# A change to a kernel

A Trainium2 kernel in Tile. Each change is traced through the code before it is run; then its result is given, and at the end why.

## The reference

~~~python
import jax, jax.numpy as jnp
from jax import lax
import numpy as np
D_MODEL = 1024
BATCH = 1
SEQ = 1024
DEPTH = 1
D_RNN = D_MODEL
RG_HEADS = 4
RG_BLOCK = D_RNN // RG_HEADS
RG_C = 8.0
CONV4_WIDTH = 4
D_CONV = D_MODEL
CONV3_WIDTH = 3
D_FF = ((8 * D_MODEL + 3 * 256 - 1) // (3 * 256)) * 256
PLE_DIM = 256
EPS = 1e-6
IN_SPLITS = (D_RNN, D_RNN, D_CONV, D_CONV, D_CONV, D_MODEL, D_MODEL)
W_IN = sum(IN_SPLITS)
IN_OFFSETS = tuple(int(v) for v in np.cumsum(IN_SPLITS)[:-1])
kernel_name = "hybrid_rglru_shortconv_block"
def rmsnorm(x, g):
    xf = x.astype(jnp.float32)
    y = xf * lax.rsqrt(jnp.mean(xf * xf, axis=-1, keepdims=True) + EPS)
    return (y * g.astype(jnp.float32)).astype(x.dtype)
def causal_depthwise_conv(x, w):
    k_w = w.shape[0]
    t = x.shape[1]
    xp = jnp.pad(x, ((0, 0), (k_w - 1, 0), (0, 0)))
    y = xp[:, 0:t] * w[0]
    for k in range(1, k_w):
        y = y + xp[:, k:k + t] * w[k]
    return y
def block_diag_linear(x, w, b):
    bsz, t, _ = x.shape
    xh = x.reshape(bsz, t, RG_HEADS, RG_BLOCK)
    y = jnp.einsum("bthi,hij->bthj", xh, w) + b
    return y.reshape(bsz, t, RG_HEADS * RG_BLOCK)
def rg_lru(x, w_r, b_r, w_i, b_i, lam):
    r = jax.nn.sigmoid(block_diag_linear(x, w_r, b_r).astype(jnp.float32))
    i = jax.nn.sigmoid(block_diag_linear(x, w_i, b_i).astype(jnp.float32))
    log_a = -RG_C * r * jax.nn.softplus(-lam.astype(jnp.float32))
    a = jnp.exp(log_a)
    mult = jnp.sqrt(-jnp.expm1(2.0 * log_a))
    u = mult * (i * x.astype(jnp.float32))
    def step(h, au):
        a_t, u_t = au
        h = a_t * h + u_t
        return h, h
    h0 = jnp.zeros((x.shape[0], x.shape[2]), jnp.float32)
    _, hs = lax.scan(step, h0, (jnp.swapaxes(a, 0, 1), jnp.swapaxes(u, 0, 1)))
    return jnp.swapaxes(hs, 0, 1).astype(x.dtype)
def hybrid_layer(x, p_i, g_mix, w_in, conv4_w, conv4_b, w_rg_r, b_rg_r, w_rg_i, b_rg_i,
                 lru_lambda, conv3_w, w_out, g_ffn, w_gate_up, w_down, g_ple, w_ple_gate, w_ple):
    h = rmsnorm(x, g_mix)
    z = h @ w_in
    rnn_x, rnn_y, conv_b, conv_c, conv_x, gate_rnn, gate_conv = jnp.split(z, IN_OFFSETS, axis=-1)
    rnn_x = causal_depthwise_conv(rnn_x, conv4_w) + conv4_b
    y_rnn = jax.nn.gelu(rnn_y) * rg_lru(rnn_x, w_rg_r, b_rg_r, w_rg_i, b_rg_i, lru_lambda)
    y_conv = conv_b * causal_depthwise_conv(conv_c * conv_x, conv3_w)
    merged = jax.nn.sigmoid(gate_rnn) * y_rnn + jax.nn.sigmoid(gate_conv) * y_conv
    x = x + merged @ w_out
    h = rmsnorm(x, g_ffn)
    g, u = jnp.split(h @ w_gate_up, 2, axis=-1)
    x = x + (jax.nn.silu(g) * u) @ w_down
    gate = jax.nn.sigmoid(rmsnorm(x, g_ple) @ w_ple_gate)
    x = x + gate * (p_i @ w_ple)
    return x
def setup_inputs(seed: int = 0) -> dict:
    key = jax.random.key(seed)
    ks = jax.random.split(key, 20)
    def nrm(k, shape, fan_in):
        return jax.random.normal(k, shape, jnp.float32) * (fan_in ** -0.5)
    def gain(k, shape):
        return 1.0 + 0.05 * jax.random.normal(k, shape, jnp.float32)
    def bias(k, shape):
        return 0.02 * jax.random.normal(k, shape, jnp.float32)
    x = jax.random.normal(ks[0], (BATCH, SEQ, D_MODEL), jnp.float32)
    p = jax.random.normal(ks[1], (DEPTH, BATCH, SEQ, PLE_DIM), jnp.float32)
    g_mix = gain(ks[2], (DEPTH, D_MODEL))
    w_in = nrm(ks[3], (DEPTH, D_MODEL, W_IN), D_MODEL)
    conv4_w = nrm(ks[4], (DEPTH, CONV4_WIDTH, D_RNN), CONV4_WIDTH)
    conv4_b = bias(ks[5], (DEPTH, D_RNN))
    w_rg_r = nrm(ks[6], (DEPTH, RG_HEADS, RG_BLOCK, RG_BLOCK), RG_BLOCK)
    b_rg_r = bias(ks[7], (DEPTH, RG_HEADS, RG_BLOCK))
    w_rg_i = nrm(ks[8], (DEPTH, RG_HEADS, RG_BLOCK, RG_BLOCK), RG_BLOCK)
    b_rg_i = bias(ks[9], (DEPTH, RG_HEADS, RG_BLOCK))
    a_c = jax.random.uniform(ks[10], (DEPTH, D_RNN), jnp.float32, minval=0.9, maxval=0.999)
    a0 = a_c ** (1.0 / RG_C)
    lru_lambda = jnp.log(a0) - jnp.log1p(-a0)
    conv3_w = nrm(ks[11], (DEPTH, CONV3_WIDTH, D_CONV), CONV3_WIDTH)
    w_out = nrm(ks[12], (DEPTH, D_MODEL, D_MODEL), D_MODEL)
    g_ffn = gain(ks[13], (DEPTH, D_MODEL))
    w_gate_up = nrm(ks[14], (DEPTH, D_MODEL, 2 * D_FF), D_MODEL)
    w_down = nrm(ks[15], (DEPTH, D_FF, D_MODEL), D_FF)
    g_ple = gain(ks[16], (DEPTH, D_MODEL))
    w_ple_gate = nrm(ks[17], (DEPTH, D_MODEL, D_MODEL), D_MODEL)
    w_ple = nrm(ks[18], (DEPTH, PLE_DIM, D_MODEL), PLE_DIM)
    g_final = gain(ks[19], (D_MODEL,))
    return {"x": x, "p": p, "g_mix": g_mix, "w_in": w_in, "conv4_w": conv4_w,
            "conv4_b": conv4_b, "w_rg_r": w_rg_r, "b_rg_r": b_rg_r, "w_rg_i": w_rg_i,
            "b_rg_i": b_rg_i, "lru_lambda": lru_lambda, "conv3_w": conv3_w, "w_out": w_out,
            "g_ffn": g_ffn, "w_gate_up": w_gate_up, "w_down": w_down, "g_ple": g_ple,
            "w_ple_gate": w_ple_gate, "w_ple": w_ple, "g_final": g_final}
def reference(x, p, g_mix, w_in, conv4_w, conv4_b, w_rg_r, b_rg_r, w_rg_i, b_rg_i,
              lru_lambda, conv3_w, w_out, g_ffn, w_gate_up, w_down, g_ple, w_ple_gate,
              w_ple, g_final):
    for i in range(DEPTH):
        x = hybrid_layer(x, p[i], g_mix[i], w_in[i], conv4_w[i], conv4_b[i], w_rg_r[i],
                         b_rg_r[i], w_rg_i[i], b_rg_i[i], lru_lambda[i], conv3_w[i], w_out[i],
                         g_ffn[i], w_gate_up[i], w_down[i], g_ple[i], w_ple_gate[i], w_ple[i])
    return rmsnorm(x, g_final)
_drawn_inputs = setup_inputs
def setup_inputs(seed=0):
    import zlib
    import numpy as np
    out = dict(_drawn_inputs(seed))
    spreads = {}
    factors = {'b_rg_r': 62.554, 'b_rg_i': 38.711, 'g_ple': 7.587}
    for name, (base, spread) in spreads.items():
        noise = np.random.default_rng([zlib.crc32(name.encode()), seed]).standard_normal(out[name].shape)
        drawn = base * np.exp(spread * noise) if base else spread * noise
        out[name] = __import__('jax').numpy.asarray(drawn.astype(out[name].dtype))
    for name, factor in factors.items():
        out[name] = (out[name] * factor).astype(out[name].dtype)
    return out
~~~

## The kernel

This version passes the check below. Parts that the changes do not touch are left out, as marked.

~~~python
from contextlib import ExitStack, nullcontext
import numpy as np
import concourse.bass as bass
import concourse.tile as tile
from concourse import mybir
from concourse.masks import make_identity
from concourse._compat import with_exitstack
F32 = mybir.dt.float32
F32R = mybir.dt.float32r
BF16 = mybir.dt.bfloat16
AF = mybir.ActivationFunctionType
ALU = mybir.AluOpType
P = 128
T = 1024
D = 1024
H = 512
DFF = 2816
NF = DFF // P
EPS = 1e-6
LEAD = 4
C_W4, C_B4, C_BR, C_BI, C_LAM, C_W3, C_GM, C_GF, C_GP, NCST = 0, 32, 40, 48, 56, 64, 88, 96, 104, 112
RX, RY, CB, CC, CX, GR, GC = range(7)
# ... lines 23 to 25 left out
def kernel_body(ctx, tc, x, pT, w_in, w_gu, w_rg, w_out, w_down, w_pg, w_ple, cst, g_fin, out):
    nc = tc.nc
    def pool(st, name, bufs):
        return st.enter_context(tc.tile_pool(name=name, bufs=bufs, reuse_waits="tile"))
    cp = ctx.enter_context(tc.tile_pool(name="cp", bufs=1))
    ops = ctx.enter_context(tc.tile_pool(name="ops", bufs=7))
    sm = ctx.enter_context(tc.tile_pool(name="sm", bufs=2))
    pp = ctx.enter_context(tc.tile_pool(name="pp", bufs=8, space=bass.MemoryType.PSUM))
    m_d = tc.dram_tile([D, T], F32, name="m_d")
    act_d = tc.dram_tile([DFF, T], F32, name="act_d")
# ... lines 36 to 38 left out
    def bank(name):
        return pp.tile([P, H], F32, tag="ps", name=name)
    def sooner(n):
        return tc.high_priority(offset=n) if n else nullcontext()
    ident = cp.tile([P, P], F32, name="ident")
    make_identity(nc, ident)
    cs = cp.tile([P, NCST], F32, name="cs")
    negc = cp.tile([P, 8], F32, name="negc")
    posc = cp.tile([P, 8], F32, name="posc")
    def col(c):
        return cs[:, c:c + 1]
    def split(hi, lo, src):
        nc.scalar.copy(hi, src)
        nc.vector.tensor_sub(lo, src, hi.bitcast(F32))
    def op_of(pieces, name):
        t = ops.tile([P, 2, 4, H], F32R, tag="op", name=name)
        k = 0
        for q in pieces:
            n = q.shape[1]
            split(t[:, 0, k:k + n], t[:, 1, k:k + n], q)
            k += n
        return t
    def each(fn, out, a, b):
        for o, i, j in zip(out, a, b):
            fn(o, i, j)
        return out
    add, sub = nc.vector.tensor_add, nc.vector.tensor_sub
    def halves(t, nk=4):
        return [t[:, 0:2], t[:, 2:nk]]
    def mm(ps, lhs, rhs, first, last, start):
        for n, (i, j) in enumerate(((1, 0), (0, 1), (0, 0))):
            nc.tensor.matmul(ps, lhs(i), rhs(j), start=start and first and n == 0,
                             stop=last and n == 2, skip_group_check=not start)
    def squares(ss, n, piece, jp):
        junk = jp.tile([P, D], BF16, tag="junk", name="junk", bufs=1)
        nc.scalar.activation(junk[:, :piece.shape[1]], piece, AF.Square, accum_out=ss[:, n:n + 1])
    def rstd(ss, nb):
        parts = ss.shape[1] // nb
        v = sm.tile([P, nb], F32, name="rv")
        if parts == 2:
            add(v, ss[:, 0:nb], ss[:, nb:2 * nb])
            ss = v
        nc.vector.tensor_scalar(out=v, in0=ss, scalar1=1.0 / D, scalar2=EPS, op0=ALU.mult, op1=ALU.add)
        s = sm.tile([P, nb], F32, name="rs")
        nc.scalar.sqrt(s, v)
        y = sm.tile([P, nb], F32, name="ry")
        nc.vector.reciprocal(y, s)
        t = sm.tile([P, nb], F32, name="rt")
        nc.vector.tensor_mul(t, y, y)
        nc.vector.tensor_mul(t, t, v)
        nc.vector.tensor_scalar(out=t, in0=t, scalar1=-0.5, scalar2=1.5, op0=ALU.mult, op1=ALU.add)
        z = sm.tile([P, nb], F32, name="rz")
        nc.vector.tensor_mul(z, y, t)
        return z
    def norm_half(xt, ss, gc, piece, spread):
        y = rstd(ss, 4)
        for b in range(4):
            if spread:
                nc.vector.tensor_scalar_mul(xt[b], xt[b], y[:, b:b + 1])
            else:
                nc.scalar.activation(xt[b], xt[b], AF.Copy, scale=y[:, b:b + 1])
        quarters = []
        for kh in range(2):
            q = [piece(), piece()]
            for k in range(4):
                kk = 4 * kh + k
                ps = bank("tp")
                for b in range(4):
                    nc.tensor.transpose(ps[:, b * P:(b + 1) * P], xt[b][:, kk * P:(kk + 1) * P], ident)
                dst = q[k // 2][:, k % 2]
                if spread and k % 2:
                    nc.vector.tensor_scalar_mul(dst, ps, col(gc + kk))
                else:
                    nc.scalar.activation(dst, ps, AF.Copy, scale=col(gc + kk))
            quarters.append(q)
        return quarters
    def right_operands(r11, r21, half1):
        o = [op_of(r11, "b11"), op_of(r21, "b21")]
        r12, r22 = half1()
        o.append(op_of(each(sub, r11, r12, r11), "t1"))
        o.append(op_of(each(sub, r11, r22, r11), "t2"))
        o.append(op_of(r22, "b22"))
# ... lines 121 to 178 stand in the diff
            sub(t[:, 1], s, t[:, 0].bitcast(F32))
            return t
# ... lines 181 to 199 stand in the diff
            w = ready[3][n]
            advance(n + 1)
            if i == 1:
                ps = X[q] = bank("X")
            elif i == 2:
                ps = bank("Z")
            elif i == 5:
# ... lines 207 to 213 stand in the diff
            if i == 1:
                s1[q] = keep(ps, "s1")
            elif i == 2:
                take(q)(0, 0, ps, s1.pop(q))
            elif i == 5:
                p5[q] = keep(ps, "p5")
            elif i == 6:
                u2[q] = keep(ps, "u2")
            elif i == 3:
                take(q)(0, 1, ps, u2.pop(q))
            elif i == 7:
                take(q)(1, 1, ps, p5.pop(q))
            else:
# ... lines 227 to 232 stand in the diff
                return op_of(a[0, 0], "a11"), op_of(b[0, 0], "b11")
            if i == 2:
                return op_of(a[0, 1], "a12"), op_of(b[1, 0], "b21")
            if i == 5:
                each(add, s1, a[1, 0], a[1, 1])
                each(sub, b[0, 0], b[0, 1], b[0, 0])
                return op_of(s1, "s1"), op_of(b[0, 0], "t1")
            if i == 6:
                each(sub, a[1, 0], a[0, 0], a[1, 0])
                each(sub, a[0, 0], s1, a[0, 0])
                each(sub, b[0, 0], b[1, 1], b[0, 0])
                return op_of(a[0, 0], "s2"), op_of(b[0, 0], "t2")
            if i == 3:
                each(sub, a[0, 1], a[0, 1], a[0, 0])
                return op_of(a[0, 1], "s4"), op_of(b[1, 1], "b22")
            if i == 7:
                each(sub, b[0, 1], b[1, 1], b[0, 1])
                return op_of(a[1, 0], "s3"), op_of(b[0, 1], "t3")
            each(sub, b[1, 0], b[1, 0], b[0, 0])
            return op_of(a[1, 1], "a22"), op_of(b[1, 0], "t4")
        order = (1, 2, 5, 6, 3, 7, 4)
        gives = {1: (0, 0), 2: (0, 0), 5: (1, 1), 6: (0, 1), 3: (0, 1), 7: (1, 1), 4: (1, 0)}
        queue = [prep(1), prep(2)]
        X = [bank("X") for _ in range(4)]
        Y = None
        for n, i in enumerate(order):
            ao, bo = queue.pop(0)
            if 0 < n < 5:
                queue.append(prep(order[n + 2]))
            if i == 2:
                banks = [bank("Z") for _ in range(4)]
            elif i == 5:
                banks = Y = [bank("Y") for _ in range(4)]
            else:
                banks = Y if i == 3 else X
            for tb in range(4):
                for k in range(nk):
                    mm(banks[tb], lambda s: ao[:, s, k, tb * P:(tb + 1) * P], lambda s: bo[:, s, k, :],
                       k == 0, k == nk - 1, i in (1, 2, 5))
                with tc.high_priority(offset=100):
                    acc(gives[i][0] * 4 + tb, gives[i][1], banks[tb])
            after(i)
            if i == 1:
                mid()
                queue.append(prep(5))
    def load(pieces, src, r0, c0):
        for q in pieces:
            n = q.shape[1]
            nc.sync.dma_start(out=q, in_=src[r0:r0 + n * P, c0:c0 + H].rearrange("(k p) t -> p k t", p=P))
            r0 += n * P
    class Frame:
        def __init__(self, st, name, nq):
            self.pq = pool(st, name + "q", nq)
            self.pb = pool(st, name + "b", 4)
            self.pa = pool(st, name + "a", 4)
            self.pr = pool(st, name + "r", 4)
            self.pj = pool(st, name + "j", 1)
        def q(self, name, nk=4):
            return halves(self.pq.tile([P, 4, H], F32, tag="q", name=name), nk)
        def xs(self, name="xt"):
            return [(self.pa if b < 4 else self.pb).tile([P, D], F32, tag="x", name=name) for b in range(8)]
        def r(self):
            return self.pr.tile([P, 2, H], F32, tag="r", name="r")
        def r_late(self):
            return self.pa.tile([P, 2, H], F32, tag="x", name="r_late")
    def x_pieces():
        for half, dh in ((0, 0), (1, 1), (0, 1), (1, 0)):
            for b in range(4 * half, 4 * half + 4):
                yield b, dh
    def load_x(src, xt, part=None):
        for b, dh in x_pieces():
            nc.sync.dma_start(out=xt[b][:, dh * H:(dh + 1) * H], in_=src[b * P:(b + 1) * P, dh * H:(dh + 1) * H])
    def stats():
        return [sm.tile([P, 8], F32, name="ss") for _ in range(2)]
    def residual(xt, ss, fr, last, store):
        def acc(b, dh, ps):
            piece = xt[b][:, dh * H:(dh + 1) * H]
            add(piece, ps, piece)
        def after(i):
            if not last:
                return
            half, dh = {3: (0, 1), 7: (1, 1), 4: (1, 0)}.get(i, (None, None))
            if half is None:
                return
            if i == 3:
                for b in range(4):
                    squares(ss[0], b, xt[b][:, 0:H], fr.pj)
                    nc.sync.dma_start(out=store[b * P:(b + 1) * P, 0:H], in_=xt[b][:, 0:H])
            for b in range(4 * half, 4 * half + 4):
                piece = xt[b][:, dh * H:(dh + 1) * H]
# ... lines 323 to 332 stand in the diff
        nc.vector.memset(warm, 1.0)
        nc.scalar.sqrt(warm, warm)
        prow, wple = fr.q("prow"), fr.q("wple")
        pl, wl = (ops.tile([P, 2, 4, H], F32R, tag="op", name=n) for n in ("o_p", "o_wple"))
        for h in range(2):
            for t, o, src in ((prow, pl, pT), (wple, wl, w_ple)):
                nc.sync.dma_start(out=t[h], in_=src[:, h * H:(h + 1) * H].rearrange("(k p) t -> p k t", p=P))
                split(o[:, 0, 2 * h:2 * h + 2], o[:, 1, 2 * h:2 * h + 2], t[h])
        xt = fr.xs()
        for b in range(8):
            nc.sync.dma_start(out=xt[b], in_=x[b * P:(b + 1) * P, :])
            if b == 0:
                nc.sync.dma_start(out=cs, in_=cst)
        ss = stats()
        def ple(dh):
            for tb in range(8):
                ps = bank("ple")
                c = (tb % 4) * P
                for k in range(2):
                    mm(ps, lambda s: pl[:, s, 2 * (tb // 4) + k, c:c + P], lambda s: wl[:, s, 2 * dh + k, :],
                       k == 0, k == 1, True)
                t = fr.pj.tile([P, H], F32, tag="peo", name="peo", bufs=2)
                nc.scalar.copy(t, ps)
                nc.sync.dma_start(out=pe_d[tb * P:(tb + 1) * P, dh * H:(dh + 1) * H], in_=t)
        ple(0)
        for b in range(4):
            squares(ss[0], b, xt[b], fr.pj)
        r11, r21 = norm_half(xt[0:4], ss[0][:, 0:4], C_GM, fr.r, True)
        ple(1)
        def half1():
            for b in range(4):
                squares(ss[1], b, xt[4 + b], fr.pj)
            return norm_half(xt[4:8], ss[1][:, 0:4], C_GM, fr.r_late, True)
# ... lines 366 to 373 stand in the diff
            return zp.tile([P, H + 4], F32, tag="z", name=name)
        def ttile(name):
            return tp.tile([P, H], F32, tag="t", name=name)
        def gathered(dst, psum, sb):
            with tc.high_priority(offset=400):
                if sb is None:
                    nc.scalar.copy(dst, psum)
                else:
                    add(dst, psum, sb)
        def halo(sec, h, blk, width):
            a, b = store[sec, h, blk, 0], store[sec, h, blk, 1]
            nc.vector.memset(a[:, 4 - width:4], 0.0)
            nc.vector.tensor_copy(b[:, 4 - width:4], a[:, H + 4 - width:H + 4])
        def both(sec, h, blk):
            return (sec, h, blk, 0) in store and (sec, h, blk, 1) in store
# ... lines 389 to 403 stand in the diff
                    xr, t = store.pop((RX, h, blk, half)), xc[blk]
# ... lines 405 to 447 stand in the diff
                    r = gates[blk, 0]
                    nc.vector.scalar_tensor_tensor(out=r, in0=squared[blk], scalar=1.0, in1=r,
                                                   op0=ALU.add, op1=ALU.mult)
                yield
                for blk in range(2):
                    nc.scalar.sqrt(gates[blk, 0], gates[blk, 0])
                yield
                for blk in range(2):
                    nc.vector.tensor_mul(xc[blk], xc[blk], gates[blk, 0])
                    hs = ztile("hs")[:, 0:H]
                    nc.vector.tensor_tensor_scan(out=hs, data0=a[blk], data1=xc[blk],
                                                 initial=0.0 if half == 0 else prev[blk][:, H - 1:H],
                                                 op0=ALU.mult, op1=ALU.add)
                    prev[blk] = hs
                    store["h", h, blk, half] = hs
                yield
        lam = cs[:, C_LAM:C_LAM + 8]
        def tiny(name):
            return sm.tile([P, 8], F32, name=name, bufs=1)
        neg, e, s, q, w = tiny("neg"), tiny("e"), tiny("s"), tiny("q"), tiny("w")
        nc.vector.tensor_scalar_mul(neg, lam, -1.0)
        nc.vector.tensor_tensor(out=w, in0=neg, in1=lam, op=ALU.max)
        nc.scalar.activation(e, w, AF.Exp, scale=-1.0)
        nc.vector.tensor_scalar_add(q, e, 2.0)
        nc.vector.reciprocal(q, q)
        nc.vector.tensor_mul(s, e, q)
        nc.vector.tensor_mul(q, s, s)
        nc.vector.memset(w, 1.0 / 19)
        for n in (17, 15, 13, 11, 9, 7, 5, 3, 1):
            nc.vector.tensor_mul(w, w, q)
            nc.vector.tensor_scalar_add(w, w, 1.0 / n)
        nc.vector.tensor_mul(w, w, s)
        nc.vector.tensor_scalar_mul(w, w, 2.0)
        nc.vector.tensor_scalar_max(neg, neg, 0.0)
# ... lines 482 to 498 stand in the diff
            return store[key]
        def gate_v(h, blk, half):
            key = h, blk, half
            if ("v", *key) not in store:
                return
            v = store["v", *key]
            for sec in (CB, GC):
                if (sec, *key) in store:
                    nc.vector.tensor_mul(v, v, store.pop((sec, *key)))
        def taker(h, sec):
            def take(blk, half, psum, sb):
                key = (h, blk, half)
                if sec in (RX, CC):
                    t = store[sec, *key] = ztile("z")
                    gathered(t[:, 4:H + 4], psum, sb)
                    if sec == RX and both(RX, h, blk):
                        halo(RX, h, blk, 3)
                        if both(RX, h, 1 - blk):
                            work.append(recurrence(h))
                    return
                t = ztile("z")[:, 0:H]
                fn = {RY: AF.Gelu_apprx_tanh, GR: AF.Sigmoid, GC: AF.Sigmoid}.get(sec)
                if fn is not None and sb is None:
                    nc.scalar.activation(t, psum, fn)
                else:
                    gathered(t, psum, sb)
                    if fn is not None:
                        later(1, lambda: nc.scalar.activation(t, t, fn))
                later(2 if fn is not None else 1, lambda: use(t, *key))
            def use(t, *key):
                h, blk, half = key
                if sec == CX:
                    c = store.pop((CC, *key))
                    nc.vector.tensor_mul(c[:, 4:H + 4], c[:, 4:H + 4], t)
                    store[CX, *key] = c
                    if both(CX, h, blk):
                        halo(CX, h, blk, 2)
                        later(1, lambda: conv3(h, blk, 0))
                        later(2, lambda: conv3(h, blk, 1))
                elif sec in (CB, GC):
                    store[sec, *key] = t
                    gate_v(*key)
                elif sec == GR:
                    hs = need(("h", *key))
                    store["g", *key] = t
                    nc.vector.tensor_mul(t, t, hs)
                else:
                    v = store.pop(("v", *key))
                    nc.vector.tensor_mul(t, t, store.pop(("g", *key)))
                    add(v, v, t)
                    r0 = (2 * h + blk) * P
                    nc.sync.dma_start(out=m_d[r0:r0 + P, half * H:(half + 1) * H], in_=v)
            return take
        def conv3(h, blk, half):
            c = 2 * h + blk
            s = store.pop((CX, h, blk, half))
            v = ztile("v")[:, 0:H]
            nc.scalar.activation(v, s[:, 4:H + 4], AF.Copy, scale=col(C_W3 + 16 + c))
            def rest():
                for k in (1, 0):
                    nc.vector.scalar_tensor_tensor(out=v, in0=s[:, k + 2:k + 2 + H], scalar=col(C_W3 + 8 * k + c),
                                                   in1=v, op0=ALU.mult, op1=ALU.add)
                store["v", h, blk, half] = v
# ... lines 562 to 569 stand in the diff
    with ExitStack() as st:
        fr = Frame(st, "p2", 5)
        r1 = raw_pair("a11b11")
        a = {(0, 0): halves(r1[:, 0])}
        b = {(0, 0): halves(r1[:, 1])}
        with tc.issue_after(loaded):
            load(a[0, 0], m_d, 0, 0)
            load(b[0, 0], w_out, 0, 0)
        a[0, 1], b[1, 0] = fr.q("a12"), fr.q("b21")
        load(a[0, 1], m_d, H, 0)
        load(b[1, 0], w_out, H, 0)
        xt = fr.xs()
        bc = raw_pair("bc")
        b[0, 1], b[1, 1] = halves(bc[:, 0]), halves(bc[:, 1])
        with tc.issue_after(loaded):
            load(b[0, 1], w_out, 0, H)
        a[1, 0], a[1, 1] = fr.q("a21"), fr.q("a22")
        load(a[1, 0], m_d, 0, H)
        load(a[1, 1], m_d, H, H)
        load_x(x, xt)
        load(b[1, 1], w_out, H, H)
        ss = stats()
        acc, after = residual(xt, ss, fr, True, x2_d)
        q_r = []
        def after2(i):
            after(i)
            if i == 3:
                q_r.extend(norm_half(xt[0:4], ss[0], C_GF, fr.r, False))
        outer(a, b, fr.q("s1"), 4, acc, after2)
        hops = right_operands(*q_r, lambda: norm_half(xt[4:8], ss[1], C_GF, fr.r_late, True))
    with ExitStack() as st:
# ... lines 601 to 606 stand in the diff
                if sb is not None:
                    t = ap.tile([P, H], F32, tag="a", name="a")
                    with tc.high_priority(offset=400):
# ... lines 610 to 622 stand in the diff
        r1 = raw_pair("a11b11")
        qs = [fr.q(n) for n in ("a12", "b21", "a21", "a22", "s1")]
        bc = raw_pair("bc")
        xt = fr.xs()
        ss = stats()
        q_r = []
        for n, (f0, nk) in enumerate(chunks):
            k = [[q[0], q[1][:, 0:nk - 2]] for q in qs]
            a = {(0, 0): halves(r1[:, 0], nk), (0, 1): k[0], (1, 0): k[2], (1, 1): k[3]}
            b = {(0, 0): halves(r1[:, 1], nk), (1, 0): k[1], (0, 1): halves(bc[:, 0], nk), (1, 1): halves(bc[:, 1], nk)}
            r0, rh = f0 * P, nk * P
            with tc.issue_after(loaded):
                load(a[0, 0], act_d, r0, 0)
                load(b[0, 0], w_down, r0, 0)
            load(a[0, 1], act_d, r0 + rh, 0)
            load(b[1, 0], w_down, r0 + rh, 0)
            with tc.issue_after(loaded):
                load(b[0, 1], w_down, r0, H)
            load(a[1, 0], act_d, r0, H)
            load(a[1, 1], act_d, r0 + rh, H)
            if n == 0:
                load_x(x2_d, xt)
            load(b[1, 1], w_down, r0 + rh, H)
            acc, after = residual(xt, ss, fr, n == 2, x3_d)
            def after4(i):
                after(i)
                if n == 2 and i == 3:
                    q_r.extend(norm_half(xt[0:4], ss[0], C_GP, fr.r, False))
            outer(a, b, k[4], nk, acc, after4)
        raws = {(j, dh): fr.q("b") for dh in range(2) for j in range(2)}
        right = {}
        for dh in range(2):
            for j in range(2):
                load(raws[j, dh], w_pg, j * H, dh * H)
        def op_b(dh):
            for j in range(2):
                right[j, dh] = op_of(raws[j, dh], "b")
        def op_in_x(pieces, name):
            t = [[fr.pa.tile([P, 2, H], F32R, tag="x", name=name) for _ in range(2)] for _ in range(2)]
            for n, q in enumerate(pieces):
                split(t[0][n], t[1][n], q)
            return lambda s, k: t[s][k // 2][:, k % 2]
        def op_a(quarters):
            o = [op_of(quarters[0], "a")]
            return [lambda s, k: o[0][:, s, k], op_in_x(quarters[1], "a")]
        gf = fr.pj.tile([P, D], F32, tag="gf", name="gf")
        nc.sync.dma_start(out=gf, in_=g_fin)
        fin, fss = {}, {}
        def gate(b, dh, left):
            ps = bank("pg")
            c = (b % 4) * P
            for n, (i, j) in enumerate(((1, 0), (0, 1), (0, 0))):
                for k in range(8):
                    nc.tensor.matmul(ps, left[k // 4](i, k % 4)[:, c:c + P], right[k // 4, dh][:, j, k % 4, :],
                                     start=n + k == 0, stop=n == 2 and k == 7)
            if b not in fin:
                t = fin[b] = fr.pq.tile([P, 2, D], F32, tag="q", name="fin")
                nc.sync.dma_start(out=t[:, 0], in_=x3_d[b * P:(b + 1) * P, :])
                nc.sync.dma_start(out=t[:, 1], in_=pe_d[b * P:(b + 1) * P, :])
                fss[b] = sm.tile([P, 2], F32, name="fss", bufs=4)
            cols = slice(dh * H, (dh + 1) * H)
            xr, pr = fin[b][:, 0, cols], fin[b][:, 1, cols]
            nc.scalar.activation(ps, ps, AF.Sigmoid)
            nc.vector.tensor_mul(pr, ps, pr)
            add(xr, xr, pr)
            squares(fss[b], dh, xr, fr.pj)
            if dh == 0:
                return
            y = rstd(fss[b], 1)
            xr = fin[b][:, 0]
            nc.vector.scalar_tensor_tensor(out=xr, in0=xr, scalar=y, in1=gf, op0=ALU.mult, op1=ALU.mult)
            nc.sync.dma_start(out=out[b * P:(b + 1) * P, :], in_=xr)
        left0 = op_a(q_r)
        op_b(0)
        for b in range(2):
            gate(b, 0, left0)
        op_b(1)
        late = [p for n in ("r12", "r22") for p in fr.q(n)]
        q_late = norm_half(xt[4:8], ss[1], C_GP, lambda: late.pop(0), True)
        for b in range(2, 4):
            gate(b, 0, left0)
        left1 = [op_of(q_late[0], "a"), op_of(q_late[1], "a")]
        left1 = [lambda s, k, o=o: o[:, s, k] for o in left1]
        for b in range(4):
            gate(b, 1, left0)
        for b in range(4, 8):
            for dh in range(2):
                gate(b, dh, left1)
# ... lines 711 to 716 left out
def _arrays(x, p, g_mix, w_in, conv4_w, conv4_b, w_rg_r, b_rg_r, w_rg_i, b_rg_i, lru_lambda, conv3_w, w_out,
# ... lines 718 to 720 left out
    gu = n(w_gate_up)[0].reshape(D, 2, NF, P).transpose(0, 2, 1, 3)
    rg = np.stack([n(w_rg_r)[0], n(w_rg_i)[0]])
    return {
# ... lines 724 to 726 left out
        "w_gu": _pair_rows(gu),
        "w_rg": c(rg.reshape(2, 4, 2, P, 256).transpose(1, 3, 0, 2, 4)),
# ... lines 729 to 750 left out
~~~

## The check

Each version is built for the chip and then run in the instruction-level simulator with its race detector on. The run must end, and the outputs must be finite and agree with the reference within bounds. A version can fail by a data race, a semaphore race, a deadlock, NaN or inf, wrong values, a read of memory that it has not written, or a refusal by the build. The simulator fills memory that was never written with NaN and refuses most reads of bytes that still belong to an earlier tile. Tile gives a tile its slot at its first write; tiles of one tag take their slots in the order in which the code first writes them, while other ready work may be reordered; a deadlock over slots is found when the kernel is built. The race detector takes semaphore waits and drains, with what follows from them, as order. Queue order serves between TensorE's matmuls and transposes, except in the row-tile case below; on another engine it does not order a compute instruction's write after an earlier compute instruction's read, whatever the distance. It also counts as data races, when nothing orders them, two engines on one PSUM bank and 32-partition quadrant, reads included; two matmuls from different row tiles of one tiling mode into one bank and quadrant; and two Pool instructions in which different Q7 cores both read or both write the same 16 partitions, the cores being counted from each operand's start partition. A wait on an engine's compute instruction covers its earlier compute instructions. Most reads of SBUF or PSUM bytes last written under another tensor's name are refused, padding included.

## Change 1, to the kernel above

~~~diff
--- before.py
+++ after.py
@@ -121,58 +121,42 @@
         o.append(op_of(each(sub, r12, r22, r12), "t3"))
         o.append(op_of(each(sub, r21, r21, r11), "t4"))
         return o
-    def stream(st, srcs, hops, take, pump=lambda: None, ahead=4, early=0):
-        wp, wr, ev, ws, wq = st
-        made = [0]
-        made_of = [0, 0, 0]
+    def stream_pools(st):
+        return {n: pool(st, n, bufs) for n, bufs in (("w1", 5), ("w2", 4), ("wp", 5), ("ev", 4), ("ws", 2), ("wq", 2))}
+    def stream(pools, srcs, hops, take, pump=lambda: None, ahead=3, early=0):
         n_pairs = len(srcs)
-        seq = []
-        for q in range(min(LEAD, n_pairs)):
-            seq += [(q, 1), (q, 2)]
+        order = (1, 2, 6, 5, 7, 3, 4)
+        lead = min(LEAD, n_pairs)
+        seq = [(q, i) for q in range(lead) for i in (1, 2)]
+        slots = []
         for q in range(n_pairs):
-            nxt = [(q + 1, i) for i in (1, 2)] if LEAD <= q + 1 < n_pairs else []
-            main = [(q, 5), (q, 6), (q, 3), (q, 7)]
-            if q and seq[-1] == (q - 1, 4) and q < LEAD:
-                seq[-1:] = [main[0], (q - 1, 4)]
-                main = main[1:]
-            seq += main + nxt[:1] + [(q, 4)] + nxt[1:]
-        raws, dma = {}, [None]
-        def raw(q, blk):
-            if (q, blk) not in raws:
-                t = wr.tile([P, 8, P], F32, tag="wr", name="raw")
-                dma[0] = nc.sync.dma_start(out=t, in_=srcs[q][blk])
-                raws[q, blk] = t[:, 0:4], t[:, 4:8]
-            return raws[q, blk]
-        def tmp(fn, a, b, name):
-            t = ws.tile([P, 4, P], F32, tag="ws", name=name)
-            fn(t, a, b)
-            return t
-        sums = {}
+            base = 5 * q if q < lead else 5 * (lead - 1) + 7 * (q - lead + 1)
+            slots += [(base + 2 * n, q, i) for n, i in enumerate(order) if n > 1 or q >= lead]
+        seq += [(q, i) for _, q, i in sorted(slots)]
+        parts, dma = {}, [None]
+        def part(q, i, j):
+            if (q, i, j) not in parts:
+                t = pools["w%d" % i].tile([P, 4, P], F32, tag="w", name="part")
+                dma[0] = nc.sync.dma_start(out=t, in_=srcs[q][i - 1][:, 4 * (j - 1):4 * j])
+                parts[q, i, j] = t
+            return parts[q, i, j]
         def source(q, i):
-            if i == 1:
-                s = raw(q, 0)[0]
-            elif i == 2:
-                s = raw(q, 0)[1]
-                if q < LEAD:
-                    del raws[q, 0]
-            elif i == 5:
-                (a11, a12), (a21, a22) = raw(q, 0), raw(q, 1)
-                s = tmp(add, a21, a22, "s1")
-                sums[q, 6] = tmp(sub, s, a11, "s2")
-            elif i == 6:
-                s = sums[q, 6]
-                (a11, a12), (a21, a22) = raw(q, 0), raw(q, 1)
-                sums[q, 3] = tmp(sub, a12, s, "s4")
-            elif i == 3:
-                s = sums[q, 3]
-            elif i == 7:
-                s = tmp(sub, raw(q, 0)[0], raw(q, 1)[0], "s3")
-            else:
-                s = raw(q, 1)[1]
-            return (s,)
+            if i < 3:
+                s = part(q, 1, i)
+                if q < lead:
+                    del parts[q, 1, i]
+                return (s,)
+            if i == 6:
+                a11, a12, a21, a22 = (part(q, *ij) for ij in ((1, 1), (1, 2), (2, 1), (2, 2)))
+                s1 = parts[q, 0, 0] = pools["ws"].tile([P, 4, P], F32, tag="ws", name="s1")
+                add(s1, a21, a22)
+                sub(a21, a11, a21)
+                sub(a11, s1, a11)
+                sub(a12, a12, a11)
+            return (parts.pop((q, *{6: (1, 1), 5: (0, 0), 7: (2, 1), 3: (1, 2), 4: (2, 2)}[i])),)
+        made = [0, 0, 0]
         def high(s):
-            made[0] += 1
-            t = (wq if made[0] % 7 == 0 else wp).tile([P, 2, 4, P], F32R, tag="wop", name="wop")
+            t = pools["wq" if made[1] % 7 > 4 else "wp"].tile([P, 2, 4, P], F32R, tag="wop", name="wop")
             nc.scalar.copy(t[:, 0], s)
             return t, s
         def low(t, s):
@@ -181,19 +165,17 @@
         steps = [(source, ahead + 2), (high, ahead + 1), (low, ahead)]
         ready = [list(seq), [], [], []]
         def advance(n):
-            for j, (fn, lead) in enumerate(steps):
-                k = made_of[j]
-                while k < min(n + lead, len(seq)):
-                    with sooner(150 if k < 2 * LEAD else 0):
-                        ready[j + 1].append(fn(*ready[j][k]))
-                    k += 1
-                made_of[j] = k
+            for j, (fn, lead_by) in enumerate(steps):
+                while made[j] < min(n + lead_by, len(seq)):
+                    with sooner(150 if made[j] < 2 * lead else 0):
+                        ready[j + 1].append(fn(*ready[j][made[j]]))
+                    made[j] += 1
         def keep(ps, name):
-            t = ev.tile([P, H], F32, tag="ev", name=name)
+            t = pools["ev"].tile([P, H], F32, tag="ev", name=name)
             with tc.high_priority(offset=400):
                 nc.scalar.copy(t, ps)
             return t
-        order = (1, 2, 5, 6, 3, 7, 4)
+        right = dict(zip((1, 2, 5, 6, 3, 7, 4), hops))
         advance(0)
         X, Y, s1, p5, u2 = {}, {}, {}, {}, {}
         for n, (q, i) in enumerate(seq):
@@ -207,7 +189,7 @@
                 ps = Y[q] = bank("Y")
             else:
                 ps = (Y if i == 3 else X)[q]
-            r = hops[order.index(i)]
+            r = right[i]
             with sooner(150 if n < early else 0):
                 for k in range(4):
                     mm(ps, lambda s: w[:, s, k, :], lambda s: r[:, s, k, :], k == 0, k == 3, i in (1, 2, 5))
@@ -227,6 +209,25 @@
                 take(q)(1, 0, ps, None)
             pump()
         return dma[0].ins
+    def deferred(work=()):
+        due, count = [], [0]
+        def later(n, fn):
+            if n:
+                due.append((count[0] + n, fn))
+            else:
+                fn()
+        def pump():
+            count[0] += 1
+            now = [fn for n, fn in due if n <= count[0]]
+            due[:] = [(n, fn) for n, fn in due if n > count[0]]
+            for fn in now:
+                fn()
+            if work and next(work[0], False) is False:
+                work.pop(0)
+        def flush():
+            while due or work:
+                pump()
+        return later, pump, flush
     def outer(a, b, s1, nk, acc, after=lambda i: None, mid=lambda: None):
         def prep(i):
             if i == 1:
@@ -323,10 +324,6 @@
                 squares(ss[half], 4 * dh + b % 4, piece, fr.pj)
                 nc.sync.dma_start(out=store[b * P:(b + 1) * P, dh * H:(dh + 1) * H], in_=piece)
         return acc, after
-    def stream_pools(st):
-        wr = pool(st, "wr", 4)
-        wp, ev, ws = pool(st, "wp", 6), pool(st, "ev", 3), pool(st, "ws", 3)
-        return wp, wr, ev, ws, pool(st, "wq", 1)
     with ExitStack() as st:
         fr = Frame(st, "p0", 5)
         warm = sm.tile([P, 1], F32, name="warm", bufs=1)
@@ -366,8 +363,8 @@
         hops = right_operands(r11, r21, half1)
     with ExitStack() as st:
         sp = stream_pools(st)
-        wp, wr = sp[:2]
-        zp = pool(st, "zp", 12)
+        wp = sp["wp"]
+        zp = pool(st, "zp", 11)
         tp = pool(st, "tp", 6)
         store = {}
         def ztile(name):
@@ -389,15 +386,34 @@
         def recurrence(h):
             prev = [None, None]
             for half in range(2):
-                xc, xo, gates, a = [], [], {}, []
+                xc, xo, rw, raw, gates, a = [], [], [], [], {}, []
                 for blk in range(2):
                     c = 2 * h + blk
                     t = ttile("xc")
                     nc.scalar.activation(t, store[RX, h, blk, half][:, 4:H + 4], AF.Identity,
                                          scale=col(C_W4 + 24 + c), bias=col(C_B4 + c))
                     xc.append(t)
-                raw = wr.tile([P, 2, 2, 256], F32, tag="wr", name="rg_raw")
-                nc.sync.dma_start(out=raw, in_=w_rg[h])
+                for g in range(2):
+                    t = sp["w2"].tile([P, 2, 256], F32, tag="w", name="rg_raw")
+                    nc.sync.dma_start(out=t, in_=w_rg[h][:, g])
+                    raw.append(t)
+                def gate_high(g):
+                    t = wp.tile([P, 2, 2, 256], F32R, tag="wop", name="rg_w")
+                    nc.scalar.copy(t[:, 0], raw[g])
+                    rw.append(t)
+                def gate_low(g):
+                    sub(rw[g][:, 1], raw[g], rw[g][:, 0].bitcast(F32))
+                def gate_mm(g):
+                    for blk in range(2):
+                        ps = gates[blk, g] = bank("rg")
+                        for it in range(2):
+                            mm(ps, lambda s: rw[g][:, s, it, blk * P:(blk + 1) * P], lambda s: xo[it][:, s],
+                               it == 0, it == 1, True)
+                def gate_out(g):
+                    for blk in range(2):
+                        t = ttile("gate")
+                        nc.scalar.activation(t, gates[blk, g], AF.Sigmoid, bias=col((C_BR, C_BI)[g] + 2 * h + blk))
+                        gates[blk, g] = t
                 yield
                 for blk in range(2):
                     c = 2 * h + blk
@@ -405,43 +421,36 @@
                     for k in (2, 1, 0):
                         nc.vector.scalar_tensor_tensor(out=t, in0=xr[:, k + 1:k + 1 + H], scalar=col(C_W4 + 8 * k + c),
                                                        in1=t, op0=ALU.mult, op1=ALU.add)
-                    yield
+                gate_high(0)
+                yield
                 for blk in range(2):
                     t = wp.tile([P, 2, H], F32R, tag="wop", name="xo")
                     nc.scalar.copy(t[:, 0], xc[blk])
                     xo.append(t)
-                yield
-                rw = wp.tile([P, 2, 2, 256], F32R, tag="wop", name="rg_w")
-                nc.scalar.copy(rw[:, 0], raw[:, 0])
+                gate_low(0)
+                yield
                 for blk in range(2):
                     sub(xo[blk][:, 1], xc[blk], xo[blk][:, 0].bitcast(F32))
-                yield
-                sub(rw[:, 1], raw[:, 0], rw[:, 0].bitcast(F32))
-                yield
-                for g, bias in ((0, C_BR), (1, C_BI)):
-                    for blk in range(2):
-                        ps = bank("rg")
-                        for it in range(2):
-                            mm(ps, lambda s: rw[:, s, it, blk * P:(blk + 1) * P], lambda s: xo[it][:, s],
-                               it == 0, it == 1, True)
-                        t = gates[blk, g] = ttile("gate")
-                        nc.scalar.activation(t, ps, AF.Sigmoid, bias=col(bias + 2 * h + blk))
-                    if g == 0:
-                        rw = wp.tile([P, 2, 2, 256], F32R, tag="wop", name="rg_w")
-                        nc.scalar.copy(rw[:, 0], raw[:, 1])
-                        yield
-                        sub(rw[:, 1], raw[:, 1], rw[:, 0].bitcast(F32))
-                    yield
-                for blk in range(2):
-                    nc.vector.tensor_mul(xc[blk], xc[blk], gates[blk, 1])
+                gate_high(1)
+                yield
+                gate_mm(0)
+                gate_low(1)
+                yield
+                gate_out(0)
+                gate_mm(1)
+                yield
+                gate_out(1)
+                for blk in range(2):
                     c = 2 * h + blk
                     r = gates[blk, 0]
                     t = ttile("a")
                     nc.scalar.activation(t, r, AF.Exp, scale=negc[:, c:c + 1])
                     nc.scalar.activation(r, r, AF.Tanh, scale=posc[:, c:c + 1])
                     a.append(t)
+                yield
                 squared = [bank("m2"), bank("m2")]
                 for blk in range(2):
+                    nc.vector.tensor_mul(xc[blk], xc[blk], gates[blk, 1])
                     nc.scalar.activation(squared[blk], a[blk], AF.Square)
                 yield
                 for blk in range(2):
@@ -482,17 +491,8 @@
         nc.vector.tensor_add(w, w, neg)
         nc.vector.tensor_scalar_mul(posc, w, 8.0)
         nc.vector.tensor_scalar_mul(negc, w, -8.0)
-        work, due, count = [], [], [0]
-        def later(n, fn):
-            due.append((count[0] + n, fn))
-        def pump():
-            count[0] += 1
-            now = [fn for n, fn in due if n <= count[0]]
-            due[:] = [(n, fn) for n, fn in due if n > count[0]]
-            for fn in now:
-                fn()
-            if work and next(work[0], False) is False:
-                work.pop(0)
+        work = []
+        later, pump, flush = deferred(work)
         def need(key):
             while key not in store:
                 next(work[0])
@@ -562,8 +562,7 @@
                 gate_v(h, blk, half)
             later(1, rest)
         loaded = stream(sp, [w_in[s * 4 + h] for h, s in PAIRS], hops, lambda n: taker(*PAIRS[n]), pump=pump, early=1)
-        while due or work:
-            pump()
+        flush()
     def raw_pair(name):
         t = ops.tile([P, 2, 4, H], F32, tag="op", name=name)
         return t
@@ -601,6 +600,7 @@
         sp = stream_pools(st)
         ap = pool(st, "ap", 10)
         held = {}
+        later, pump, flush = deferred()
         def swiglu(f):
             def take(blk, half, psum, sb):
                 t = psum
@@ -610,13 +610,16 @@
                         add(t, psum, sb)
                 if blk == 0:
                     nc.scalar.activation(t, t, AF.Silu)
-                    held[f, half] = t
-                else:
-                    r = held.pop((f, half))
-                    nc.vector.tensor_mul(r, t, r)
-                    nc.sync.dma_start(out=act_d[f * P:(f + 1) * P, half * H:(half + 1) * H], in_=r)
+                held[f, blk, half] = t
+                if (f, 1 - blk, half) in held:
+                    later(1 if sb is not None else 0, lambda: product(half))
+            def product(half):
+                r, u = held.pop((f, 0, half)), held.pop((f, 1, half))
+                nc.vector.tensor_mul(r, u, r)
+                nc.sync.dma_start(out=act_d[f * P:(f + 1) * P, half * H:(half + 1) * H], in_=r)
             return take
-        loaded = stream(sp, [w_gu[f] for f in range(NF)], hops, swiglu, early=3)
+        loaded = stream(sp, [w_gu[f] for f in range(NF)], hops, swiglu, pump, early=3)
+        flush()
     with ExitStack() as st:
         fr = Frame(st, "p4", 5)
         chunks = ((0, 3), (6, 4), (14, 4))
~~~

### Trace

1. The hunks, in the diff's order.
 - `stream_pools`: a dict with w1 5, w2 4, wp 5, ev 4, ws 2, wq 2.
 - `stream`: `ahead=3`, order 1, 2, 6, 5, 7, 3, 4, with `seq` sorted by slot keys. `part` loads quarter blocks [P,4,P] into w1 or w2. `source` forms s1 in a ws tile and s3, s2, s4 in place over a21, a11, a12.
 - `high` chooses wq for index%7 in {5,6}. `advance` keeps the counts in `made`. `right` maps i to the hop operands.
 - `deferred` factors out later/pump/flush, and the old `stream_pools` goes.
 - zp falls from 12 to 11.
 - `recurrence`: two rg_raw tiles from w2, helper functions, fewer yields.
 - swiglu: `held[f, blk, half]` with a deferred `product`.

2. Space in the first streamed phase. Before: wr 4×4096 + wp 6×4096 + ev 3×2048 + ws 3×2048 + wq 4096 = 57344. After: 5×2048 + 4×2048 + 5×4096 + 4×2048 + 2×2048 + 2×4096 = 59392. That is +2048, and one z tile (516×4 = 2064) goes, so the net is -16 bytes. The swiglu phase has only `ap` 10 beside these pools, which is less than zp plus tp. Space closes.

3. Does the new order 1, 2, 6, 5, 7, 3, 4 still give the right sums? X holds P1, then +P6, kept as u2, then +P7, taken with p5 as block (1,1), then +P4 for (1,0). Y holds P5, kept as p5, then +P3 with u2 for (0,1). p5 exists before 7 and u2 before 3. X and Y are started only by i = 1 and i = 5. `right = dict(zip((1, 2, 5, 6, 3, 7, 4), hops))` keeps the hops' own order. The combination is unchanged.

4. Are the in-place forms right? s1 = a21+a22; then a21 becomes a11-a21 = s3; a11 becomes s1-a11 = s2; a12 becomes a12-s2 = s4. The map pops 6→(1,1), 5→(0,0), 7→(2,1), 3→(1,2), 4→(2,2). Each is the operand that the old code gave. As values they are right, provided nobody still needs the originals a11 and a12.

5. Who still needs them? For q < lead, `del parts[q, 1, i]` makes i = 6 load fresh tiles, so nobody does. For q >= lead the entry stays, so (q,1), (q,2) and (q,6) share the tiles. The distances in `seq` now decide.
 Keys: lead = 4. q=3: base 15, keys 19, 21, 23, 25, 27 for 6, 5, 7, 3, 4. q=4: base 5×3+7×1 = 22, keys 22 (i=1), 24 (i=2), 26 (i=6), 28 and on. q=2 ends at 22.
 Sorted near there: (2,4)@22, (4,1)@22, (3,7)@23, (4,2)@24, (3,3)@25, (4,6)@26.
 With eight leading entries, the indices are (2,4)=24, (4,1)=25, (3,7)=26, (4,2)=27, (3,3)=28, (4,6)=29.
 So (4,2) and (4,6) are two places apart.

6. How far does `low` trail `source`? `steps = [(source, ahead + 2), (high, ahead + 1), (low, ahead)]` with ahead = 3: `advance(N)` makes sources through N+4, highs through N+3, lows through N+2, in that order inside the call. After the start each call adds one of each.
 advance(24): source 28, high 27, low 26.
 advance(25): source 29, high 28, low 27.
 Source 29 is (4,6), which runs `sub(a12, a12, a11)`. Only afterwards does low 27, for (4,2), run `sub(t[:, 1], s, t[:, 0].bitcast(F32))`, where s is that same a12 tile, returned by `high` as `return t, s`.

7. Does anything protect it? `part` returns the cached `parts[q, i, j]`, so s is the same tile. Tile tracks dependencies in traced order: the in-place sub is traced after high 27 read a12 and before low 27 reads it. The dependency therefore makes low 27 read s4. The hi part is the rounded a12, while lo becomes s4 - hi(a12). The three matmul terms then give about s4·b21 for P2 instead of a12·b21. No copy is made between.
 The first operand escapes: low 25, (4,1), falls in advance(23), before source 29.

8. Is it one pair only? q=5: base 29, (5,2)@31, (4,3)@32, (5,6)@33, again a gap of two. In general (q,2) is base+3 past base-1, with the (q-1,3) key at base+3 between keys base+2 and base+4; nothing else of q-1 falls there, since its last keys are base+3 and base+5. The gap is two for every q from 4 on. So block (0,0), taken at i = 2 with s1, is wrong in those pairs of both streams: all 22 gate_up blocks from f = 4 on, and every w_in pair from 4 on.

9. Remaining slots. w2 at the first half, if RX is pair 0 (PAIRS is in left-out lines): at (0,4), index 14, sources run through 19 and lows through 17. Live are pair 1's a22 and pair 2's two, so the second rg_raw waits for low 19. That comes from a high traced at n=15, before `gate_high(1)`'s wop tile, so no cycle appears. If `need` drove the generator forward, the order could differ; the deciding PAIRS lines are left out, as is the z count under zp 11.
 ws: low of (1,5), index 13, precedes source 16, so two slots suffice.
 wq: indices 5 and 6 mod 7 take two slots in turn, each released by its own four k-steps of matmul.

10. PSUM and recurrence. At `gate_mm(0)` X1, X2, X3 and Y2 are live with two rg banks, six of eight. `gate_out(0)` frees its two before `gate_mm(1)` asks. Each rg_w is written by `gate_high` and `gate_low` before its matmul. No unwritten read appears.

11. swiglu. `product` pops `(f,0,half)` and `(f,1,half)`, both present when it is scheduled; `half` is local to each take call. `flush()` runs before the pool closes. When sb is None, t is the PSUM bank and the product reads it at once. For half 0, r is the i = 2 tile with s1 in SBUF and u the i = 4 PSUM tile: one PSUM input, legal. This closes.

12. Could the wrong block turn into NaN? s4 has ordinary magnitude, the sigmoid and tanh inputs stay finite, and the square root's argument is tanh times (a²+1), not negative where posc·r is not negative. Finite values are expected. All accesses to the tile are ordered by Tile, so it is no race. The certain fault is step 7's: a12 overwritten before its low half is taken, met on every schedule. Deadlock over zp or w2 stays only a possibility on unseen lines. The forecast is finite outputs that miss the reference.

Verdict before the run: it gives wrong values (chance of passing: 4 in 100).

### Result

The version gave wrong values.

~~~text
output 0 (1, 1024, 1024): relative error 6.429e-01 (under 2e-2 is asked for); farthest at (0, 404, 320): 0.8622158765792847 for -4.434624195098877
~~~

## Trying a fix

Step 7 found it: `sub(a12, a12, a11)` is traced before the low half of (q,2). The message's relative error 6.429e-01 is that P2 mixture; the farthest element alone locates nothing. The repair must put that sub after this low: in `source` at i = 5, four places past (q,2).

~~~diff
--- before.py
+++ after.py
@@ -153,6 +153,9 @@
                 sub(a21, a11, a21)
                 sub(a11, s1, a11)
-                sub(a12, a12, a11)
-            return (parts.pop((q, *{6: (1, 1), 5: (0, 0), 7: (2, 1), 3: (1, 2), 4: (2, 2)}[i])),)
+                return (a11,)
+            if i == 5:
+                a12 = parts[q, 1, 2]
+                sub(a12, a12, parts.pop((q, 1, 1)))
+            return (parts.pop((q, *{5: (0, 0), 7: (2, 1), 3: (1, 2), 4: (2, 2)}[i])),)
         made = [0, 0, 0]
         def high(s):
~~~

Low k is traced in advance(k-2), source k+4 in advance(k), so a12 is intact for P2. The sub still precedes source 3. It sits two places after source 6, traced before low 6, so a11 still holds s2 and its slot is released no later. No load, tile or byte moves. A value fault hidden by the first one is the main remaining risk. Chance of passing: 90 in 100.

The patched version passed the check.

The run passed: with the a12 sub moved to i = 5, the outputs meet the bound and no race or deadlock shows; the patched version was not run on a chip. The patch cures the fault and keeps the quarter-block loads, all in-place sums and the look-ahead. The forecast's "two places after source 6" is false for q = 0: (0,6) is index 8 and (0,5) index 9. Source 9 is still traced before low 8.

## Why change 1 failed

The rule comes from the code, with Tile following traced order: an in-place sum over a cached operand must be traced after that operand's last reader, which here is `low`, not `high`. Before the change these lines were protected because `tmp` wrote fresh ws tiles and left the raws alone. A chip would compute the same wrong sums, since the program itself orders them so. The error per block was not run.

The trace in hindsight. The forecast was right, by the real cause: steps 5 to 7 decided it, and indices 24 to 29, the gap of two and the `advance(25)` limits recount correctly. Step 8 is false in "all 22 gate_up blocks from f = 4 on": NF is 22, so f = 4 to 21 makes 18. Its phrase "(q,2) is base+3 past base-1" is also wrong: the key of (q,2) is base+2, as the same sentence's "between keys base+2 and base+4" has it, and the gap of two stands. Step 2's 57344 and 59392 recount correctly, and its -16 is the net in unpadded bytes; with tiles padded to 32 bytes per partition a z tile takes 2080 bytes and the net is -32, so space closes all the same. Step 9's w2 slots and step 10's live banks rested on the left-out PAIRS lines. The possible deadlock in steps 9 and 12 did not occur: the failing version built and ran to finite output, and the patched version has the same pools.

To carry over. When a change forms sums in place over staged operands, find the last reader of each original in a look-ahead pipeline, and check the order of the stages within one call, not only the distance between entries.
